# A change to a kernel

A Trainium2 kernel in raw Bass. Each change is traced through the code before it is run; then its result is given, and at the end why.

## The inputs

From the reference program:

~~~python
D_MODEL = 1024
BATCH = 1
SEQ = 2048
DEPTH = 2
GRID_W = 64
CTX_LEN = 256
D_MIX = 1024
FOUR_GROUPS = 4
FOUR_DIM = 64
D_FOUR = FOUR_GROUPS * FOUR_DIM
NA_HEADS = 6
NA_HEAD_DIM = 64
D_NA = NA_HEADS * NA_HEAD_DIM
NA_KH = 8
NA_KW = 16
GLA_HEADS = 4
GLA_DK = 48
GLA_DV = 96
D_GLA_K = GLA_HEADS * GLA_DK
D_GLA_V = GLA_HEADS * GLA_DV
GLA_RANK = 16
GLA_TAU = 16.0
GLA_CHUNK = 64
ROPE_BASE = 10000.0
EPS = 1e-6
IN_SIZES = (D_FOUR, D_FOUR, D_NA, D_NA, D_NA, D_NA, D_GLA_K, D_GLA_K, D_GLA_V, D_GLA_V, GLA_RANK, GLA_RANK)
D_IN = sum(IN_SIZES)
IN_SPLITS = tuple(int(s) for s in np.cumsum(IN_SIZES)[:-1])
_first_inputs = first_inputs
_narrow_inputs = first_inputs
DEPTH_2 = 1
N_HEADS = 8
HEAD_DIM = 64
ATTN_WIDTH = N_HEADS * HEAD_DIM
DILATIONS = ((128, 1), (512, 4), (2048, 16))
BLK = 128
ROPE_THETA = 10000.0
GMLP_GROUPS = 4
GMLP_WIDTH = D_MODEL // 2
GMLP_GROUP_DIM = GMLP_WIDTH // GMLP_GROUPS
CHUNK = 128
IN_COLS = 4 * ATTN_WIDTH + 3 * GMLP_WIDTH
def setup_inputs(seed=0):
    out = dict(first_inputs(seed))
    for name, value in second_inputs(seed + 1).items():
        if name != "x":
            out[name + "_2"] = value
    return out
def setup_inputs(seed=0):
    import zlib
    import numpy as np
    out = dict(_drawn_inputs(seed))
    spreads = {}
    factors = {'ctx': 3.016,
     'q_norm_2': 8.0,
     'k_norm_2': 8.0,
     'ln_v_g_2': 5.587,
     'ln_v_b_2': 6.109,
     'b_spatial_2': 2.918,
     'g_ple_2': 2.861,
     'b_ple_gate_2': 2.991}
    for name, (base, spread) in spreads.items():
        noise = np.random.default_rng([zlib.crc32(name.encode()), seed]).standard_normal(out[name].shape)
        drawn = base * np.exp(spread * noise) if base else spread * noise
        out[name] = __import__('jax').numpy.asarray(drawn.astype(out[name].dtype))
    for name, factor in factors.items():
        out[name] = (out[name] * factor).astype(out[name].dtype)
    return out
~~~

## The kernel

This version passes the check below. Parts that the changes do not touch are left out, as marked.

~~~python
import math
import numpy as np
import concourse.bass as bass
from concourse import mybir
from contextlib import contextmanager
F32 = mybir.dt.float32
F32R = mybir.dt.float32r
I32 = mybir.dt.int32
ALU = mybir.AluOpType
ACT = mybir.ActivationFunctionType
AX = mybir.AxisListType
D = 1024
KC = D // 128
LX, LC = 2048, 256
LT = LX + LC
NT = LT // 128
NX = LX // 128
DEPTH = 2
EPS = 1e-6
D_FOUR, D_NA, D_GK, D_GV = 256, 384, 192, 384
# ... lines 21 to 24 left out
GH, GDK, GDV, RANK, CH = 4, 48, 96, 16, 64
NCH = LT // CH
CM = 12
TM = 1024 + D_NA + D_GV
# ... lines 29 to 35 left out
class Phase:
    def __init__(self, nc, name):
        self.nc, self.name = nc, name
    def sb(self, name, shape, dt=F32):
        return self.nc.alloc_sbuf_tensor(f"{self.name}_{name}", list(shape), dt)
    def ps(self, name, shape=(128, 512)):
        return self.nc.alloc_psum_tensor(f"{self.name}_{name}", list(shape), F32)
    def sem(self, name):
        return self.nc.alloc_semaphore(f"{self.name}_{name}")
class Split:
    def __init__(self, alloc, name, shape):
        self.hi, self.lo = alloc(f"{name}_hi", shape, F32R), alloc(f"{name}_lo", shape, F32R)
# ... lines 48 to 55 left out
def phase(nc, name):
    with nc.cleanup_on_exit():
        yield Phase(nc, name)
def bcast_rows(row_ap, n, parts=128):
    return row_ap.rearrange("(a n) -> a n", a=1).to_broadcast([parts, n])
class FirstTokens:
    def __init__(self, P, nc, area, src, eps):
        self.nc, self.eps = nc, eps
        self.xb = [x.rearrange("p (t d) -> p t d", t=2) for x in (area[:, 0:2 * D], area[:, 2 * D:4 * D])]
        self.ss = P.sb("ss", [128, 2, 4])
        self.x_in = [P.sem(f"x_in{j}") for j in range(3)]
        self.ss_ok, self.xn_ok = P.sem("ss_ok"), P.sem("xn_ok")
        self.src = src
    def load(self, sp, h):
        g, t = h // 2, 4 * (h // 2 % 4) + 2 * (h % 2)
        sp.dma_start(self.xb[h % 3], self.src(g).rearrange("(t p) d -> p t d", p=128)[:, t:t + 2, :]).then_inc(self.x_in[h % 3], 16)
    def squares(self, act, h, out):
# ... lines 73 to 76 left out
        act.activation(self.ss[:, h % 2, 2:4], self.ss[:, h % 2, 0:2], ACT.Sqrt, scale=1.0 / D, bias=self.eps[:, 0:1]).then_inc(self.ss_ok, 1)
# ... lines 78 to 85 left out
def ada_phase(nc, io, keep, tokens):
    with phase(nc, "ada") as P:
# ... lines 88 to 96 left out
        c_in, b_in, c_ok, rows_ok, cols_ok, mm_ok = [P.sem(s) for s in ("c_in", "b_in", "c_ok", "rows_ok", "cols_ok", "mm_ok")]
        wv = io["w_ada"].rearrange("l (k p) n -> l k p n", p=128)
        with nc.Block() as block:
            @block.sync
            def _(sp):
                sp.dma_start(cs[:, :, :], io["cT"]).then_inc(c_in, 16)
# ... lines 103 to 106 left out
                for r in range(2):
                    sp.dma_start(brow[r:r + 1, :], io["b_ada"][0:1, 0:2 * D]).then_inc(b_in, 16)
                sp.dma_start(nw[:, :], io["norm_wT"][0:1, :, :].rearrange("a p k -> p (a k)")).then_inc(b_in, 16)
            @block.scalar
            def _(act):
                act.wait_ge(c_in, 16)
# ... lines 113 to 130 left out
            def _(dve):
# ... lines 132 to 134 left out
                dve.wait_ge(b_in, 48)
# ... lines 136 to 146 left out
def rank_rows(io):
    flat = io["branch"].rearrange("a t c -> (a t c)")
    return flat[4 * 128 * LT:4 * 128 * LT + 2 * RANK * LT].rearrange("(d r t) -> d r t", d=2, t=LT)
def decay_sums(io, hh, d):
    flat = io["branch"].rearrange("a t c -> (a t c)")
    return flat[0:4 * 128 * LT].rearrange("(x p t) -> x p t", p=128, t=LT)[2 * hh + d, :, :]
class Rotation:
    def __init__(self, P, nc, io, tables, chunks):
        self.nc, self.io, self.chunks = nc, io, chunks
        self.cs, self.sn = tables[:, 0:LX], tables[:, LX:2 * LX]
        self.perm = P.sb("perm", [128, 128])
        (self.perm_in, self.table_in, self.rot_mm, self.rot_ok) = [P.sem(n) for n in (
            "perm_in", "table_in", "rot_mm", "rot_ok")]
        self.rank_out = [P.sem(f"rank_out{j}") for j in range(2)]
    def plan(self, blocks, bank):
        self.bank = bank
        self.at = {n: r for r, n in enumerate(n for n, (c, a, b) in enumerate(blocks) if c in self.chunks and a < LX)}
        self.rank = {n: r for r, n in enumerate(n for n, (c, a, b) in enumerate(blocks) if c == self.chunks[0])}
    def load(self, sp):
        sp.dma_start(self.perm[:, :], self.io["rope_perm"]).then_inc(self.perm_in, 16)
        for x, t in enumerate((self.cs, self.sn)):
            sp.dma_start(t, self.io["rope_cs"][:, x, :]).then_inc(self.table_in, 16)
    def store_ranks(self, sp, n, a, b, z):
        r = self.rank[n]
        for d in range(2):
            sp.dma_start(rank_rows(self.io)[d, :, a:b], z[64 * d + GDK:64 * d + GDK + RANK, 0:b - a]).then_inc(self.rank_out[r % 2], 16)
    def turn(self, pe, n, z):
        r = self.at[n]
# ... lines 175 to 178 left out
        self.nc.tensor.matmul(self.bank[r % 2][:, :], self.perm[:, :], z[:, :], start=True, stop=True).then_inc(self.rot_mm, 1)
    def dve(self, dve, n, a, z):
        nc, r = self.nc, self.at[n]
        t = self.bank[r % 2]
# ... lines 183 to 188 left out
        nc.vector.tensor_tensor(t[:, :], t[:, :], self.sn[:, a:a + 512], ALU.mult)
        dve.drain()
        nc.vector.tensor_tensor(z[:, :], z[:, :], t[:, :], ALU.add).then_inc(self.rot_ok, 1)
# ... lines 192 to 198 stand in the diff
        self.acc = area[:, 1536:2560].rearrange("p (s n) -> p s n", s=2)
        self.ones = P.sb("mones", [128, 1])
        self.pick = P.sb("mpick", [128, 2, 2])
        self.brow = area[0:2, 2560:3072]
        self.grow = area[0:2, 3072:3584]
        self.bt = area[64:64 + 2 * KC, 2560:2560 + 128]
        self.bc = P.sb("mbc", [128, 2 * KC])
        self.nw = P.sb("mnw", [128, KC])
        self.sums = P.ps("msums", (128, 1024))
        self.cols, self.rows = self.sums[:, 0:512], self.sums[:, 512:1024]
        self.w_in = [P.sem(f"mw_in{j}") for j in range(3)]
        (self.w_used, self.one_ok, self.b_in, self.col_in, self.acc_ok, self.red_mm, self.row_ok, self.g_out) = [P.sem(n) for n in (
            "mw_used", "mone_ok", "mb_in", "mcol_in", "macc_ok", "mred_mm", "mrow_ok", "mg_out")]
    def pool(self, pool):
        io, D2 = self.io, 2 * D
# ... lines 214 to 216 left out
        for j, (l, c0) in enumerate(self.chunks):
            if j < self.NG:
                if j >= 1:
                    pool.wait_ge(self.row_ok, j)
                    pool.dma_start(gate_rows(io, self.chunks[j - 1][0])[:, self.chunks[j - 1][1] - D2:self.chunks[j - 1][1] - D2 + 512],
                                   self.grow[:, :]).then_inc(self.g_out, 16)
                for r in range(2):
                    pool.dma_start(self.brow[r:r + 1, :], io["b_ada"][l:l + 1, c0:c0 + 512]).then_inc(self.b_in, 16)
# ... lines 225 to 229 left out
            if j == self.NG:
                pool.wait_ge(self.row_ok, self.NG)
                pool.dma_start(gate_rows(io, 1)[:, 512:D], self.grow[:, :]).then_inc(self.g_out, 16)
        pool.wait_ge(self.g_out, 16 * self.NG)
# ... lines 234 to 260 left out
    def step(self, dve, j, k):
        nc, i = self.nc, KC * j + k
        if k == 0 and j >= 1:
            dve.wait_ge(self.red_mm, j)
        dve.wait_ge(self.w_in[i % 3], 16 * (i // 3 + 1))
        for s in range(2):
            if k == 0:
                last = nc.vector.tensor_scalar(self.acc[:, s, :], self.w[i % 3][:, :], self.keep["cs"][:, k, s:s + 1], None, ALU.mult)
            else:
                last = nc.vector.scalar_tensor_tensor(self.acc[:, s, :], self.w[i % 3][:, :], self.keep["cs"][:, k, s:s + 1],
                                                      self.acc[:, s, :], ALU.mult, ALU.add)
        last.then_inc(self.w_used, 1)
        if k == KC - 1:
            dve.drain().then_inc(self.acc_ok, 1)
        else:
            dve.drain()
    def row(self, dve, j):
        dve.wait_ge(self.red_mm, j + 1)
        dve.wait_ge(self.b_in, 32 * (j + 1))
        if j >= 1:
            dve.wait_ge(self.g_out, 16 * j)
        self.nc.vector.tensor_tensor(self.grow[:, :], self.rows[0:2, :], self.brow[:, :], ALU.add).then_inc(self.row_ok, 1)
    def reduced(self, n):
        j, p = (n - self.start) // self.period - 1, (n - self.start) % self.period
# ... lines 285 to 295 stand in the diff
        nc.vector.tensor_copy(bc[:, :], self.cols[:, 4 * KC:6 * KC])
        dve.drain()
        for s in range(2):
# ... lines 299 to 303 left out
def norm_transpose(P, nc, src, hT, ident, eps, groups, scale_of, shift_of, ahead=None, normed=False):
# ... lines 305 to 309 left out
    tp = [P.ps(f"ntp{b}") for b in range(4)]
# ... lines 311 to 319 left out
    with nc.Block() as block:
# ... lines 321 to 346 left out
        def _(act):
            for g, n in enumerate(groups):
# ... lines 349 to 355 left out
                act.activation(ss[:, g % 2, 4:4 + n], ss[:, g % 2, 0:n], ACT.Sqrt,
                               scale=1.0 / D, bias=eps[:, 0:1]).then_inc(ss_ok, 1)
# ... lines 358 to 412 left out
def norm_project_cm(P, nc, tokens, hT, ident, scale_of, shift_of, normed, ahead, w, dst, ends, area, rotation, mod=None):
# ... lines 414 to 434 left out
    with nc.Block() as block:
        @block.sync
        def _(sp):
# ... lines 438 to 441 left out
            def load(c):
                if c >= 2:
                    sp.wait_ge(w_ok, c - 1)
                sp.dma_start(raw[c % 2][:, :, :], w(c)).then_inc(w_in[c % 2], 16)
# ... lines 446 to 452 left out
            def store(n):
                c, a, b = blocks[n]
                if n in rotation.at:
                    sp.wait_ge(rotation.rot_ok, rotation.at[n] + 1)
# ... lines 457 to 459 left out
            for n, (c, a, b) in enumerate(blocks):
# ... lines 461 to 466 left out
                elif n == first[c] and c + 1 == NC:
                    sp.wait_ge(rotation.rot_ok, len(rotation.at))
# ... lines 469 to 596 left out
        def _(act):
            def evac(h):
                for kk in (1, 3):
# ... lines 600 to 602 left out
                    for j in range(2):
                        k = 2 * kk + j
                        act.activation(tm[1 + kk // 2][:, j, :], tp[1][:, 256 * j:256 * (j + 1)], ACT.Identity, scale=scale_of(k, h // 2), bias=shift_of(k, h // 2))
                    act.drain().then_inc(tp_act, 1)
                    act.activation(hT.hi[:, 2 * kk:2 * kk + 2, cols(h)], tm[1 + kk // 2], ACT.Copy).then_inc(hi_act, 1)
                    if kk == 1 and not normed and 1 <= h < NH - 1:
                        tokens.squares(act, h + 1, mod.sums)
# ... lines 610 to 619 left out
class FirstChunk:
    def __init__(self, P, src, width):
        self.raw = P.sb("traw", [128, KC, 512])
        self.w_in = P.sem("tw_in")
        self.src, self.width = src, width
    def load(self, sp):
        sp.dma_start(self.raw[:, :, 0:self.width], self.src).then_inc(self.w_in, 16)
# ... lines 627 to 675 stand in the diff
        act.activation(s, s, ACT.Exp, scale=-1.0)
        act.drain()
        act.activation(s, s, ACT.Ln, bias=1.0).then_inc(self.ln_ok, 1)
    def dve(self, dve, u):
        hh, d, a, w = self.place(u)
# ... lines 681 to 690 left out
def project_tm(P, nc, hT, first, w, dst, widths, funcs, tiles, heads=None, spatial=None, decays=None):
    n_chunks, width = len(funcs), max(widths)
    at = [sum(tiles[:c]) for c in range(n_chunks + 1)]
# ... lines 694 to 696 left out
    acc = [P.ps(f"tacc{b}") for b in range(3)]
# ... lines 698 to 700 left out
    units = {n: u for u, n in enumerate(at[c] + t for c in range(n_chunks) if funcs[c] is None for t in range(tiles[c]))}
    mm_ok, ev = [P.sem(s) for s in ("tmm_ok", "tev")]
    with nc.Block() as block:
        @block.sync
        def _(sp):
# ... lines 706 to 710 left out
            def load(c):
                sp.wait_ge(lo_dve, KC // 2 * c)
                sp.wait_ge(lo_pool, KC // 2 * c)
                sp.dma_start(raw[:, :, 0:widths[c]], w(c)).then_inc(w_in, 16)
# ... lines 715 to 734 left out
        def _(pe):
            for c in range(n_chunks):
                for t in range(tiles[c]):
# ... lines 738 to 748 left out
                    pe.drain().then_inc(mm_ok, 1) if t == tiles[c] - 1 else last.then_inc(mm_ok, 1)
# ... lines 750 to 808 left out
class Neighbourhood:
    def __init__(self, P, last):
        self.last = last
        self.q = P.sb("q", [128, 3, LX if last else LT])
        self.kk = P.sb("k", [128, 3, LT])
        self.t2 = P.sb("t2", [128, NA_H, 15, GRID])
        self.ti = P.sb("ti", [128, NA_H, 9 * GRID + LC])
        self.cmask = P.sb("cmask", [128, GRID])
        self.pad = P.sb("pad", [90, 128])
        self.q_in, self.k_in, self.pad_ok, self.pad_in, self.pad_out, self.t_in, self.z_ok = [P.sem(s) for s in (
            "q_in", "k_in", "pad_ok", "pad_in", "pad_out", "t_in", "tz_ok")]
# ... lines 820 to 825 left out
    def load_tokens(self, eng, io):
        eng.dma_start(self.q[:, :, :], io["zcm"][2:5, :, 0:LX if self.last else LT].rearrange("c p t -> p c t")).then_inc(self.q_in, 16)
        eng.dma_start(self.kk[:, :, :], io["zcm"][5:8, :, :].rearrange("c p t -> p c t")).then_inc(self.k_in, 16)
# ... lines 829 to 839 left out
    def scale(self, nc, pool):
        pool.wait_ge(self.z_ok, 1)
        pool.wait_ge(self.q_in, 16)
        for c in range(3):
            nc.gpsimd.tensor_scalar(self.q[:, c, :], self.q[:, c, :], NA_D ** -0.5, None, ALU.mult)
    def bias(self, nc, dve):
# ... lines 846 to 857 left out
def fourier_phase(nc, l, io, keep, na):
    with phase(nc, f"four{l}") as P:
# ... lines 860 to 880 left out
        with nc.Block() as block:
            @block.sync
            def _(sp):
                sp.dma_start(dch[:, :, :, :], io["dft_ch"]).then_inc(w_in, 16)
                sp.dma_start(wf[:, :, :], io["w_four"][l:l + 1, :, :, :].rearrange("a p k n -> p (a k) n")).then_inc(w_in, 16)
                sp.dma_start(fx[:, :, 0:LF], io["zcm"][0:2, :, 0:LF].rearrange("c p t -> p c t")).then_inc(fx_in, 16)
# ... lines 887 to 962 left out
            def _(dve):
# ... lines 964 to 969 left out
                na.bias(nc, dve)
# ... lines 971 to 976 left out
            def _(act):
                for t in range(1, NAB, 2):
                    act.wait_ge(ab_mm, t + 1)
                    act.activation(ab[:, t, :], acc[3][:, :], ACT.Copy).then_inc(ab_act, 1)
                for t in range(N2):
                    act.wait_ge(y_mm, t + 1)
# ... lines 983 to 989 stand in the diff
        s_sb = [P.sb(f"s{j}", [128, 832]) for j in range(3)]
        pt = [P.sb(f"pt{j}", [128, 2, 7, 128]) for j in range(2)]
# ... lines 992 to 994 left out
        o = [P.sb(f"o{j}", [128, D_NA]) for j in range(2)]
        sp_ps = [P.ps(f"sp{j}", (128, 1024)) for j in range(2)]
        tpa, tpb = P.ps("tpa"), P.ps("tpb")
        ops, otp = P.ps("ops"), P.ps("otp")
        (v_in, s_mm, m_ok, e_ok, ta_mm, tb_mm, ta_ev, tb_ev, pv_mm, ot_ev, back_mm, pz_ok, o_ev) = [P.sem(s) for s in (
            "v_in", "s_mm", "m_ok", "e_ok", "ta_mm", "tb_mm", "ta_ev", "tb_ev", "pv_mm", "ot_ev", "back_mm", "pz_ok", "o_ev")]
        o_out = [P.sem(f"o_out{j}") for j in range(2)]
        tiles = []
        for i in range(ROWS // 2):
            w0 = min(max(2 * i - 4, 0), ROWS - KH)
            inner = 2 <= i < ROWS // 2 - 2
            tiles.append((128 * i, w0, 9 if inner else 8, w0 - 2 * i + 7, inner))
        for i in range(0 if na.last else LC // 128):
            tiles.append((LX + 128 * i, 0, 0, 0, False))
        units = [(i, h) for i in range(len(tiles)) for h in range(NA_H)]
# ... lines 1010 to 1012 left out
        def key_tiles(i):
            _, w0, nr, _, _ = tiles[i]
# ... lines 1015 to 1020 left out
        with nc.Block() as block:
            @block.sync
# ... lines 1023 to 1028 stand in the diff
                    sp.wait_ge(o_out[j], 16 * (len(tiles) // 2))
            @block.tensor
            def _(pe):
                def score_pair(p):
                    i, c = units[2 * p][0], units[2 * p][1] // 2
                    tok, w0, nr, _, _ = tiles[i]
# ... lines 1035 to 1038 left out
                    for a, b, k0 in spans:
                        for h in range(2):
                            last = nc.tensor.matmul(sp_ps[h][:, a:b], q[64 * h:64 * h + 64, c, tok:tok + 128],
                                                    kk[64 * h:64 * h + 64, c, k0:k0 + b - a], start=True, stop=True)
# ... lines 1043 to 1078 left out
                pe.wait_ge(na.k_in, 16)
                score_pair(0)
                for p in range(NP + 2):
# ... lines 1082 to 1087 left out
                    if p == 1:
                        pe.wait_ge(v_in, 16)
# ... lines 1090 to 1095 left out
            def _(dve):
                def softmax_max(n):
# ... lines 1098 to 1103 left out
                    ps, ss, m = sp_ps[h % 2], s_sb[n % 3], st[:, i % 2, h, :]
# ... lines 1105 to 1108 left out
                    if nr:
                        bias = t2[:, h, b0:b0 + nr, :].rearrange("p r c -> p (r c)")
# ... lines 1111 to 1147 left out
            def _(act):
                def exps(n):
                    i, h = units[n]
                    w = tiles[i][2] * GRID + 256
# ... lines 1152 to 1155 left out
                    act.activation(s_sb[n % 3][:, 0:w], s_sb[n % 3][:, 0:w], ACT.Exp, scale=-1.0, bias=m[:, 1:2],
# ... lines 1157 to 1163 left out
                for n in range(NU):
# ... lines 1165 to 1171 left out
                    ks = key_tiles(units[n][0])
                    last = act.activation(pt[n // 2 % 2][:, n % 2, 4:6, :], tpb[:, 0:256].rearrange("p (a b) -> p a b", b=128), ACT.Copy)
                    if ks[-1][2] == 64:
# ... lines 1175 to 1181 stand in the diff
    fwd = list(range(LX // CH, NCH)) + list(range(LX // CH))
    order = [fwd, list(range(NCH - 1, LX // CH - 1, -1)) + list(range(LX // CH - 1, -1, -1))]
    KG = (NT + 3) // 4
    with phase(nc, f"gla{l}") as P:
# ... lines 1186 to 1194 stand in the diff
        eb = P.sb("eb", [128, 2, 2, NCH])
        S = P.sb("S", [128, 2, NCH, GDV])
        at = P.sb("at", [128, 2, 2, CH])
        asum = [P.sb(f"asum{j}", [128, 2, 128]) for j in range(2)]
        o = [P.sb(f"o{j}", [128, 2 * GDV]) for j in range(2)]
        bank = [P.ps(f"bank{n}") for n in range(8)]
        aps = [[bank[2 * j + h] for h in range(2)] for j in range(2)]
        ops = [bank[4], bank[5]]
        ups = [[bank[b] for b in pair] for pair in ((6, 7), (0, 1), (2, 3), (4, 5), (6, 7), (6, 7), (6, 7))]
        back_bank = lambda hh, j: bank[6 + j % 2 if hh else 4 + j % 4]
        UB = 5
        batches = [range(s0, min(s0 + UB, NCH - 1)) for s0 in range(0, NCH - 1, UB)]
        NB = len(batches)
        NS = NCH - 1
        tiles = [n for j in range(NX // 2) for n in (NX // 2 - 1 - j, NX // 2 + j)]
# ... lines 1210 to 1237 stand in the diff
                        sp.wait_ge(m["o_ok"], NO)
                        wo.load(sp, l, io)
                    sp.wait_ge(m["o_ok"], g + 1)
# ... lines 1241 to 1245 left out
            def _(pe):
# ... lines 1247 to 1255 left out
                            last = nc.tensor.transpose(back_bank(hh, j)[:, (t - 4 * g) * 128:(t - 4 * g + 1) * 128],
                                                       ke[hh][d][:, t * 128:(t + 1) * 128], keep["ident"][:, :])
                        last.then_inc(m["kt_mm"], 1)
# ... lines 1259 to 1265 stand in the diff
                        pe.wait_ge(m["o_ok"], NO)
                    if i == 4:
                        pe.wait_ge(m["s_ok"], NS * hh + batches[0][-1] + 1)
                    elif i > 4:
                        pe.wait_ge(m["s_ok"], NS * hh + batches[i - 1][-1] + 1)
                    for s in batches[i]:
                        for d in range(2):
                            c = order[d][s]
                            p0 = 64 * (c % 2)
                            for h in range(2):
                                last = nc.tensor.matmul(ups[i][c % 2][64 * h:64 * h + 64, (s - batches[i][0]) * GDV:(s - batches[i][0] + 1) * GDV],
                                                        kt[d][p0:p0 + 64, c // 2, 64 * h:64 * h + 64],
                                                        v[p0:p0 + 64, c // 2, (2 * hh + h) * GDV:(2 * hh + h + 1) * GDV], start=True, stop=True)
                    last.then_inc(m["u_mm"], 1)
                def products(g):
                    hh, n = g // NO, tiles[g % NO]
# ... lines 1282 to 1285 left out
                    for d in range(2):
                        for x in range(2):
                            for h in range(2):
                                cc = h ^ x
                                c = 2 * n + cc
                                last = nc.tensor.matmul(aps[g % 2][h][64 * cc:64 * cc + 64, d * CH:(d + 1) * CH],
                                                        kd[hh][d][64 * h:64 * h + 64, c * CH:(c + 1) * CH],
                                                        qd[hh][d][64 * h:64 * h + 64, c * CH:(c + 1) * CH], start=True, stop=True)
                    last.then_inc(m["a_mm"], 1)
                def outputs(g):
# ... lines 1296 to 1304 left out
                    for d in range(2):
                        for x in range(2):
                            for h in range(2):
                                cc = h ^ x
# ... lines 1309 to 1332 left out
            def _(dve):
                def keys_decayed(hh, d):
                    dve.wait_ge(m["exp_k"], 2 * hh + d + 1)
                    dve.wait_ge(k_in[hh], 16)
# ... lines 1337 to 1342 left out
                def queries_decayed(hh, d):
                    dve.wait_ge(m["exp_q"], 2 * hh + d + 1)
                    dve.wait_ge(q_in[hh], 16)
                    nc.vector.tensor_tensor(qd[hh][d][:, 0:LQ], q[hh][:, 0:LQ], qd[hh][d][:, 0:LQ], ALU.mult).then_inc(m["qd_ok"], 1)
# ... lines 1347 to 1383 left out
                dve.wait_ge(m["cst_in"], 32)
# ... lines 1385 to 1394 left out
            def _(act):
                def exp_keys(hh, d):
                    act.wait_ge(b_in[hh][d], 16)
# ... lines 1398 to 1401 left out
                    act.activation(kd[hh][d][:, :], qd[hh][d][:, :], ACT.Exp, scale=-1.0 / 16).then_inc(m["exp_k"], 1)
                def exp_queries(hh, d):
                    act.drain()
                    act.activation(qd[hh][d][:, 0:LQ], qd[hh][d][:, 0:LQ], ACT.Exp, scale=1.0 / 16, bias=ls[:, 0:1]).then_inc(m["exp_q"], 1)
# ... lines 1406 to 1412 left out
                def values_out(g):
# ... lines 1414 to 1416 left out
                    for h in range(2):
                        last = act.activation(o[g % 2][:, h * GDV:(h + 1) * GDV], ops[h][:, 0:GDV], ACT.Copy)
# ... lines 1419 to 1429 left out
                for n in range(NO):
                    if n == 6:
                        keys_out(1, 0)
                    elif n == 8:
                        keys_out(1, 1)
# ... lines 1435 to 1443 stand in the diff
        for k in range(KC):
            sp.dma_start(self.raw[k], io["w_out"][l:l + 1, k * 128:(k + 1) * 128, :].rearrange("a p n -> p (a n)")).then_inc(self.raw_in[k], 16)
def normed_rows(io, t):
    return io["z2"][t * 128:(t + 1) * 128, D:2 * D] if t < NX else io["z2"][(t - NX) * 128:(t - NX + 1) * 128, 2 * D:3 * D]
def out_phase(nc, l, io, keep, wo):
    NO = NX if l == DEPTH - 1 else NT
# ... lines 1450 to 1454 left out
    with phase(nc, f"out{l}") as P:
        raw, raw_in = wo.raw, wo.raw_in
        w = Split(P.sb, "w", [128, KC, D])
        gate = P.sb("gate", [128, 2, D])
        gw = P.sb("gw", [128, GH, GDV])
# ... lines 1460 to 1464 left out
        sq = P.sb("sq", [128, GH, GDV])
        ss = P.sb("ss", [128, 2, 2, GH])
# ... lines 1467 to 1483 left out
        with nc.Block() as block:
            @block.sync
            def _(sp):
                for t in range(NO):
# ... lines 1488 to 1492 left out
                    sp.dma_start(gt[t % 2][:, :], io["ztm"][rows, 0:D]).then_inc(ld[t % 2], 16)
# ... lines 1494 to 1497 left out
                    if t == 0:
                        for h in range(GH):
                            sp.dma_start(gw[:, h, :], io["gla_norm_w"][l:l + 1, :].to_broadcast([128, GDV])).then_inc(gw_in, 16)
# ... lines 1501 to 1521 left out
            def _(dve):
                def mixed(t):
# ... lines 1524 to 1531 left out
                    if t == 0:
                        dve.wait_ge(gw_in, 16 * GH)
# ... lines 1534 to 1603 left out
            def _(act):
                def root(t):
                    act.wait_ge(ss_ok, t + 1)
                    act.activation(ss[:, t % 2, 1, :], ss[:, t % 2, 0, :], ACT.Sqrt, scale=1.0 / GDV, bias=keep["eps"][:, 0:1]).then_inc(sr_ok, 1)
                def rms(t):
# ... lines 1609 to 1613 left out
                    act.activation(ns[:, t % 2, 1:2], ns[:, t % 2, 0:1], ACT.Sqrt, scale=1.0 / D, bias=keep["eps"][:, 0:1]).then_inc(rms_ok, 1)
                def squared(t):
# ... lines 1616 to 1618 left out
                    act.activation(nb[:, t % 2, 1:2], nb[:, t % 2, 0:1], ACT.Sqrt, scale=1.0 / D, bias=keep["eps"][:, 0:1]).then_inc(sq_ok, 1)
                def scaled(t):
# ... lines 1621 to 1623 left out
                    act.activation(xn[t % 2][:, :], x[t % NXB][:, :], ACT.Identity, scale=nb[:, t % 2, 1:2]).then_inc(xn_ok, 1)
# ... lines 1625 to 1673 left out
class HeadNormRope:
    def __init__(self, P, nc, io, keep):
        self.nc, self.io, self.keep = nc, io, keep
        self.pos_i = P.sb("pos", [128, NX], I32)
        self.pos_f = P.sb("posf", [128, NX])
        self.inv = P.sb("inv", [128, 32])
        self.ang = P.sb("ang", [128, NX, 32])
        self.trn = P.sb("trn", [128, NX, 32])
        self.sc = P.sb("sc", [128, 2, NX, 32])
        self.wqk = P.sb("wqk", [128, 2, HD])
        self.x = [P.sb(f"x{j}", [128, HB, HD]) for j in range(2)]
        self.sq = [P.sb(f"sq{j}", [128, HB, HD]) for j in range(2)]
        self.pr = P.sb("pr", [128, 2, HB, 32])
        self.pp = P.sb("pp", [128, 2, HB, 32])
        self.ss = P.sb("ss", [128, 2, 2, HB])
        (self.cst_in, self.red_ok, self.sc_ok, self.sq_ok, self.ss_ok, self.sr_ok, self.n_ok, self.y_dve, self.y_pool,
         self.pp_ok) = [P.sem(s) for s in ("cst_in", "red_ok", "sc_ok", "sq_ok", "ss_ok", "sr_ok", "n_ok", "y_dve",
                                           "y_pool", "pp_ok")]
    def load(self, sp):
        io = self.io
        for dst, src in ((self.pos_i[:, :], io["positions"]), (self.inv[:, :], bcast_rows(io["inv_freq"], 32)),
                         (self.wqk[:, 0, :], bcast_rows(io["q_norm"], HD)), (self.wqk[:, 1, :], bcast_rows(io["k_norm"], HD))):
            sp.dma_start(dst, src).then_inc(self.cst_in, 16)
# ... lines 1697 to 1700 left out
    def tables_dve(self, dve):
# ... lines 1702 to 1709 left out
        dve.wait_ge(self.cst_in, 64)
# ... lines 1711 to 1737 left out
    def act(self, act, u, bank):
# ... lines 1739 to 1741 left out
        act.activation(self.sq[j][:, :, :].rearrange("p h d -> p (h d)"), bank[:, :], ACT.Square).then_inc(self.sq_ok, 1)
        act.wait_ge(self.ss_ok, u + 1)
        act.activation(self.ss[:, j, 1, :], self.ss[:, j, 0, :], ACT.Sqrt, scale=1.0 / HD,
                       bias=self.keep["eps"][:, 0:1]).then_inc(self.sr_ok, 1)
# ... lines 1746 to 1783 left out
class SpatialNorm:
    def __init__(self, P, nc, io, keep):
        self.nc, self.io, self.keep = nc, io, keep
        self.g, self.b = P.sb("lg", [128, 512]), P.sb("lb", [128, 512])
        self.bn = P.sb("bn", [128, 6])
        self.mv = P.sb("mv", [128, 2, 4])
        self.cst_in, self.sd_ok, self.sr_ok, self.v_ok = [P.sem(s) for s in ("ln_in", "sd_ok", "ln_sr", "v_ok")]
    def load(self, sp):
        sp.dma_start(self.g[:, :], bcast_rows(self.io["ln_v_g"], 512)).then_inc(self.cst_in, 16)
        sp.dma_start(self.b[:, :], bcast_rows(self.io["ln_v_b"], 512)).then_inc(self.cst_in, 16)
    def act(self, act, t):
        mv = self.mv[:, t % 2, :]
        act.wait_ge(self.sd_ok, t + 1)
        act.activation(mv[:, 2:3], mv[:, 1:2], ACT.Sqrt, bias=self.keep["eps"][:, 0:1]).then_inc(self.sr_ok, 1)
    def dve(self, dve, t, v, ev, n):
        vec, mv = self.nc.vector, self.mv[:, t % 2, :]
        dve.wait_ge(ev, n)
        if t == 0:
            dve.wait_ge(self.cst_in, 32)
# ... lines 1803 to 1816 left out
class FinalWeights:
    def __init__(self, P):
        self.wo = Split(P.sb, "wo", [128, KC, D])
        self.raw_in = [P.sem(f"raw_in{j}") for j in range(2)]
        self.hi_ok, self.lo_ok, self.plain_in = P.sem("hi_ok"), P.sem("lo_ok"), P.sem("plain_in")
    def load(self, sp, io, raw, k):
        if k >= 2:
            sp.wait_ge(self.lo_ok, k - 1)
        sp.dma_start(raw[k % 2][:, :], io["w_out2"][k * 128:(k + 1) * 128, :]).then_inc(self.raw_in[k % 2], 16)
# ... lines 1826 to 1832 left out
    def split(self, nc, pool, raw, k):
        pool.wait_ge(self.raw_in[k % 2], 16 * (k // 2 + 1))
        nc.gpsimd.tensor_copy(self.wo.hi[:, k, :], raw[k % 2][:, :]).then_inc(self.hi_ok, 1)
        pool.wait_ge(self.hi_ok, k + 1)
        nc.gpsimd.tensor_tensor(self.wo.lo[:, k, :], raw[k % 2][:, :], self.wo.hi[:, k, :].bitcast(F32), ALU.subtract).then_inc(self.lo_ok, 1)
def branch_phase(nc, io, keep, fw):
# ... lines 1839 to 1847 left out
    with phase(nc, "br") as P:
# ... lines 1849 to 1885 left out
        with nc.Block() as block:
# ... lines 1887 to 2033 left out
            def _(act):
# ... lines 2035 to 2042 left out
                def exps(s):
# ... lines 2044 to 2046 left out
                    for a in range(2):
                        for h in range(2):
                            c = 512 + 4 * (s % 2) + 2 * a + h
                            last = act.activation(s_sb[s % 2][:, a, h, c0:256], s_sb[s % 2][:, a, h, c0:256], ACT.Exp, scale=-1.0,
                                                  bias=o[n % 3][:, c:c + 1], accum_out=o[n % 3][:, c + 8:c + 9])
# ... lines 2052 to 2071 left out
def mixed_phase(nc, io, keep, fw):
    with phase(nc, "mo") as P:
        wo = fw.wo
# ... lines 2075 to 2087 left out
        (cst_in, wsT_mm, wsT_ok, ed_ok, ex_ok, sg_mm, sg_ev, mx_ok, t_mm, hi_act, t_ev, o_mm, h_ok, sq_ok) = [P.sem(n) for n in (
# ... lines 2089 to 2095 left out
        with nc.Block() as block:
            @block.sync
            def _(sp):
                def load(t):
                    if t >= 3:
                        sp.wait_ge(mx_ok, t - 2)
                    sp.dma_start(z[t % 3][:, :, :].rearrange("p a b -> p (a b)"), io["z2"][rows(t), 1536:WB]).then_inc(ldz[t % 3], 16)
                    sp.dma_start(ob[t % 3][:, :, :], io["branch"][:, rows(t), :].rearrange("b p c -> p b c")).then_inc(ldo[t % 3], 16)
                sp.dma_start(ws[:, :, :], io["w_spatial"].rearrange("g t s -> t g s")).then_inc(cst_in, 16)
                sp.dma_start(tril[:, :], io["tril"]).then_inc(cst_in, 16)
                sp.dma_start(bs[:, :], io["b_spatial"]).then_inc(cst_in, 16)
# ... lines 2107 to 2130 left out
            def _(pe):
# ... lines 2132 to 2155 left out
                pe.wait_ge(cst_in, 16 * NCST)
# ... lines 2157 to 2267 left out
def last_phase(nc, io, keep, fw):
    with phase(nc, "fin") as P:
# ... lines 2270 to 2283 left out
        (cst_in, rs_ok, r_ok, w_hi, w_dve, w_pool, hn_ok, t_mm, p_mm, hi_act, t_ev, g_mm, pl_mm, gb_ok, sg_ok, out_ok) = [P.sem(n) for n in (
# ... lines 2285 to 2291 left out
        with nc.Block() as block:
            @block.sync
            def _(sp):
                def load(t):
                    if t >= 4:
                        sp.wait_ge(out[t % 4], 16 * (t // 4))
                    sp.dma_start(h[t % 4][:, :], io["xres"][rows(t), :]).then_inc(ldh[t % 4], 16)
                    if t >= 2:
                        sp.wait_ge(p_mm, t - 1)
                    sp.dma_start(pl[t % 2][:, :], io["p2"][rows(t), :]).then_inc(ldp[t % 2], 16)
                sp.dma_start(gp[:, :], io["g_ple_T"]).then_inc(cst_in, 16)
                sp.dma_start(bg[:, :], bcast_rows(io["b_ple_gate"], D)).then_inc(cst_in, 16)
# ... lines 2304 to 2316 left out
            def _(pe):
# ... lines 2318 to 2330 left out
                for t in range(NX):
# ... lines 2332 to 2341 left out
                    last.then_inc(g_mm, 1)
# ... lines 2343 to 2352 left out
            def _(dve):
# ... lines 2354 to 2359 left out
                def take(t):
                    dve.wait_ge(p_mm, t + 1)
                    dve.wait_ge(t_mm, t + 1)
                    if t >= 2:
                        dve.wait_ge(g_mm, t - 1)
# ... lines 2365 to 2376 left out
                def gated(t):
                    dve.wait_ge(g_mm, t + 1)
# ... lines 2379 to 2393 left out
                dve.wait_ge(cst_in, 32)
# ... lines 2395 to 2410 left out
            def _(act):
                def take(t):
                    act.wait_ge(p_mm, t + 1)
                    if t >= 2:
                        act.wait_ge(g_mm, t - 1)
# ... lines 2416 to 2418 left out
                    if t == 0:
                        act.wait_ge(cst_in, 32)
# ... lines 2421 to 2427 left out
                act.activation(fw.ss[:, 1, :], fw.ss[:, 0, :], ACT.Sqrt, scale=1.0 / D, bias=keep["eps"][:, 0:1]).then_inc(rs_ok, 1)
# ... lines 2429 to 2436 left out
def second_block(nc, io, keep):
# ... lines 2438 to 2458 left out
    with phase(nc, "fw") as P:
        fw = FinalWeights(P)
        branch_phase(nc, io, keep, fw)
        with phase(nc, "fg") as G:
# ... lines 2463 to 2465 left out
def first_layer(nc, l, io, keep):
    last = l == DEPTH - 1
    xin = (lambda g: io["x"] if g < 4 else io["ctx"]) if l == 0 else (lambda g: io["z2"][0:LX, D:2 * D] if g < 4 else io["z2"][0:LC, 2 * D:3 * D])
    with phase(nc, f"tw{l}") as W:
# ... lines 2470 to 2474 left out
        with nc.cleanup_on_exit():
            hT = Split(nc.alloc_sbuf_tensor, f"hT_{l}", [128, KC, LT])
            with phase(nc, f"cm{l}") as P:
                order = [0, 1, 8, 9, 10, 11, 2, 3, 4, 5, 6, 7]
                ends = [LX if last and c in (0, 1, 2, 3, 4, 9) else LT for c in order]
                late = P.sb("area", [128, 3584])
                norm_project_cm(P, nc, tokens, hT, keep["ident"],
                                lambda k, g: keep["scale"][:, k, g // 4:g // 4 + 1],
                                lambda k, g: keep["shift"][:, k, g // 4:g // 4 + 1], l > 0, first.load,
                                lambda c: io["w_cm"][l * CM + order[c], :, :, :], lambda c, a, b: io["zcm"][order[c], :, a:b], ends, [area, late],
                                Rotation(P, nc, io, area, (2, 3, 4, 5)), None if last else Modulation(P, nc, io, keep, late))
            with phase(nc, f"tm{l}") as P:
                tiles = [NX if last else NT] * 2 + [NT] * 2
# ... lines 2488 to 2501 stand in the diff
        "eps": nc.alloc_sbuf_tensor("eps", [128, 1], F32),
        "cs": nc.alloc_sbuf_tensor("cs", [128, KC, 2], F32),
        "shift": nc.alloc_sbuf_tensor("shift", [128, KC, 2], F32),
        "scale": nc.alloc_sbuf_tensor("scale", [128, KC, 2], F32),
    }
    with phase(nc, "start") as P:
# ... lines 2508 to 2520 left out
def laid_out(a):
    f = lambda n: np.ascontiguousarray(a[n])
    sizes = (256, 256, 384, 384, 384, 384, 192, 192, 384, 384, 16, 16)
    at = np.cumsum((0,) + sizes)
    w = f("w_in")
    fx, fg, nq, nk, nv, ng, gq, gk, gv, gg, zf, zb = (w[:, :, at[i]:at[i + 1]] for i in range(12))
    def heads_padded(t, n=GH):
        out = np.zeros(t.shape[:-1] + (n, 64), t.dtype)
        out[..., :GDK] = t.reshape(t.shape[:-1] + (n, GDK))
# ... lines 2530 to 2533 left out
    def chunks(t, m):
        L = t.shape[0]
        return np.ascontiguousarray(t.reshape(L, KC, 128, -1, m).transpose(0, 3, 2, 1, 4).reshape(-1, 128, KC, m))
    wa = np.zeros((DEPTH, 64, 256), np.float32)
    wa[:, 0:RANK] = heads_padded(f("w_alpha_fwd"))
    wa[:, 32:32 + RANK] = heads_padded(f("w_alpha_bwd"))
    ba = np.stack([heads_padded(f("b_alpha_fwd")), heads_padded(f("b_alpha_bwd"))], 1)
    ba = ba.reshape(DEPTH, 4, 128).transpose(0, 2, 1)
# ... lines 2542 to 2611 left out
    io = {n: nc.dram_tensor(f"in_{n}", v.shape, mybir.dt.from_np(v.dtype), kind="ExternalInput").ap()
          for n, v in arrays.items()}
# ... lines 2614 to 2616 left out
        io[n] = nc.dram_tensor(f"scr_{n}", s, F32, kind="ExternalOutput" if n in debug else "Internal").ap()
# ... lines 2618 to 2627 left out
~~~

## The check

Each version is built for the chip and then run in the instruction-level simulator with its race detector on. The run must end, and the outputs must be finite and agree with the reference within bounds. A version can fail by a data race, a semaphore race, a deadlock, NaN or inf, wrong values, a read of memory that it has not written, or a refusal by the build. The simulator fills memory that was never written with NaN and refuses most reads of bytes that still belong to an earlier tile. The race detector takes semaphore waits and drains, with what follows from them, as order. Queue order serves between TensorE's matmuls and transposes, except in the row-tile case below; on another engine it does not order a compute instruction's write after an earlier compute instruction's read, whatever the distance. It also counts as data races, when nothing orders them, two engines on one PSUM bank and 32-partition quadrant, reads included; two matmuls from different row tiles of one tiling mode into one bank and quadrant; and two Pool instructions in which different Q7 cores both read or both write the same 16 partitions, the cores being counted from each operand's start partition. A wait on an engine's compute instruction covers its earlier compute instructions. Most reads of SBUF or PSUM bytes last written under another tensor's name are refused, padding included.

## Change 1, to the kernel above

~~~diff
--- before.py
+++ after.py
@@ -192,7 +192,7 @@
 class Modulation:
     def __init__(self, P, nc, io, keep, area):
         self.nc, self.io, self.keep = nc, io, keep
-        self.start, self.period = 9, 6
+        self.start, self.period = 26, 4
         self.chunks = [(0, 2 * D), (0, 2 * D + 512), (1, 2 * D), (1, 2 * D + 512)] + [(1, n * 512) for n in range(4)]
         self.NG = 4
         self.w = [area[:, j * 512:(j + 1) * 512] for j in range(3)]
@@ -285,11 +285,11 @@
         return j if p == 1 and 0 <= j < len(self.chunks) else None
     def dve(self, dve, n):
         j, p = (n - self.start) // self.period, (n - self.start) % self.period
-        if p == 2 and 1 <= j <= self.NG:
+        if p == 1 and 1 <= j <= self.NG:
             self.row(dve, j - 1)
-        if 0 <= j < len(self.chunks) and p >= 2:
-            self.step(dve, j, 2 * p - 4)
-            self.step(dve, j, 2 * p - 3)
+        if 0 <= j < len(self.chunks) and p >= 1:
+            for k in range(3 * p - 3, min(3 * p, KC)):
+                self.step(dve, j, k)
     def columns(self, dve):
         nc, bc = self.nc, self.bc
         dve.wait_ge(self.red_mm, len(self.chunks))
@@ -627,49 +627,53 @@
 class DecaySums:
     def __init__(self, P, nc, l, io, tiles):
         self.nc, self.l, self.io = nc, l, io
-        self.z, self.wa, self.ba = P.sb("dz", [64, 512]), P.sb("dwa", [64, 256]), P.sb("dba", [128, 4])
+        self.z, self.wa, self.ba = P.sb("dz", [128, 512]), P.sb("dwa", [128, 128]), P.sb("dba", [128, 4])
         self.start, self.g, self.s = P.sb("dstart", [128, 512]), P.sb("dg", [128, 512]), P.sb("ds", [128, 512])
-        self.bank = P.ps("dbank")
+        self.bank = [P.ps(f"dbank{j}") for j in range(4)]
         (self.c_in, self.z_in, self.g_mm, self.g_ev, self.ln_ok, self.b_ok, self.b_out) = [P.sem(n) for n in (
             "dc_in", "dz_in", "dg_mm", "dg_ev", "dln_ok", "db_ok", "db_out")]
-        self.at = {sum(tiles[:c]) + 3 * j: 5 * c + j for c in range(4) for j in range(5)}
+        self.at = {sum(tiles[:c]) + 3 * j + 1: 5 * c + j for c in range(4) for j in range(5)}
     def place(self, u):
         a = 512 * (u // 4)
         return u // 2 % 2, u % 2, a, min(512, LT - a)
     def ranks(self, sp, seg):
         a, w = 512 * seg, min(512, LT - 512 * seg)
         if seg:
-            sp.wait_ge(self.g_mm, 4 * seg)
-        for d in range(2):
-            sp.dma_start(self.z[32 * d:32 * d + RANK, 0:w], rank_rows(self.io)[d, :, a:a + w]).then_inc(self.z_in, 16)
+            sp.wait_ge(self.g_mm, seg)
+        for j in range(4):
+            sp.dma_start(self.z[32 * j:32 * j + RANK, 0:w], rank_rows(self.io)[j % 2, :, a:a + w]).then_inc(self.z_in, 16)
     def load(self, sp):
         l, io = self.l, self.io
-        sp.dma_start(self.wa[:, :], io["w_alpha"][l:l + 1, :, :].rearrange("a p n -> p (a n)")).then_inc(self.c_in, 16)
+        self.ranks(sp, 0)
+        for hh in range(2):
+            sp.dma_start(self.wa[64 * hh:64 * hh + 64, :], io["w_alpha"][l:l + 1, :, hh * 128:(hh + 1) * 128].rearrange("a p n -> p (a n)")).then_inc(self.c_in, 16)
         sp.dma_start(self.ba[:, :], io["b_alpha"][l:l + 1, :, :].rearrange("a p n -> p (a n)")).then_inc(self.c_in, 16)
         sp.dma_start(self.start[:, :], io["chunk_start"][:, 0:512]).then_inc(self.c_in, 16)
-        self.ranks(sp, 0)
     def store(self, sp, u):
         hh, d, a, w = self.place(u)
         sp.wait_ge(self.b_ok, u + 1)
         sp.dma_start(decay_sums(self.io, hh, d)[:, a:a + w], self.g[:, 0:w]).then_inc(self.b_out, 16)
-        if u % 4 == 3 and u < 19:
+        if u % 4 == 0 and u < 16:
             self.ranks(sp, u // 4 + 1)
     def pe(self, pe, u):
-        hh, d, a, w = self.place(u)
+        if u % 4:
+            return
         if u == 0:
-            pe.wait_ge(self.c_in, 48)
+            pe.wait_ge(self.c_in, 64)
         else:
             pe.wait_ge(self.g_ev, u)
-        pe.wait_ge(self.z_in, 32 * (u // 4 + 1))
-        self.nc.tensor.matmul(self.bank[:, 0:w], self.wa[32 * d:32 * d + RANK, hh * 128:(hh + 1) * 128],
-                              self.z[32 * d:32 * d + RANK, 0:w], start=True, stop=True).then_inc(self.g_mm, 1)
+        pe.wait_ge(self.z_in, 64 * (u // 4 + 1))
+        w = self.place(u)[3]
+        for j in range(4):
+            last = self.nc.tensor.matmul(self.bank[j][:, 0:w], self.wa[32 * j:32 * j + RANK, :], self.z[32 * j:32 * j + RANK, 0:w], start=True, stop=True)
+        last.then_inc(self.g_mm, 1)
     def act(self, act, u):
         hh, d, a, w = self.place(u)
         g, s = self.g[:, 0:w], self.s[:, 0:w]
-        act.wait_ge(self.g_mm, u + 1)
+        act.wait_ge(self.g_mm, u // 4 + 1)
         if u:
             act.wait_ge(self.b_out, 16 * u)
-        act.activation(g, self.bank[:, 0:w], ACT.Identity, bias=self.ba[:, 2 * d + hh:2 * d + hh + 1]).then_inc(self.g_ev, 1)
+        act.activation(g, self.bank[u % 4][:, 0:w], ACT.Identity, bias=self.ba[:, 2 * d + hh:2 * d + hh + 1]).then_inc(self.g_ev, 1)
         act.drain()
         act.activation(s, g, ACT.Abs)
         act.drain()
@@ -983,7 +987,7 @@
                     if t >= 4:
                         act.wait_ge(y_out[t % 4], 16 * (t // 4))
                     act.activation(yo[t % 4][:, :], acc[4 + t % 2][:, :], ACT.Copy).then_inc(y_ev, 1)
-def neighbourhood_phase(nc, l, io, keep, na):
+def neighbourhood_phase(nc, l, io, keep, na, pre):
     with phase(nc, f"na{l}") as P:
         q, kk, t2, ti = na.q, na.kk, na.t2, na.ti
         v = P.sb("v", [128, NT, D_NA])
@@ -1023,6 +1027,8 @@
             def _(sp):
                 sp.dma_start(v[:, :, :], io["ztm"][:, 1024:1024 + D_NA].rearrange("(t p) c -> p t c", p=128)).then_inc(v_in, 16)
                 for i, t in enumerate(tiles):
+                    if i == 2:
+                        pre.load(sp, io)
                     sp.wait_ge(o_ev, i + 1)
                     sp.dma_start(io["mix"][t[0]:t[0] + 128, 256:640], o[i % 2][:, :]).then_inc(o_out[i % 2], 16)
                 for j in range(2):
@@ -1175,7 +1181,7 @@
                         last = act.activation(pt[n // 2 % 2][0:64, n % 2, 6, :], tpb[0:64, 256:384], ACT.Copy)
                     last.then_inc(tb_ev, 1)
                 values_out(NP - 1)
-def gla_phase(nc, l, io, keep, wo):
+def gla_phase(nc, l, io, keep, wo, pre):
     last_layer = l == DEPTH - 1
     NO = NX if last_layer else NT
     LQ = LX if last_layer else LT
@@ -1186,9 +1192,10 @@
         mask = P.sb("mask", [128, 2, CH], I32)
         ls = P.sb("ls", [128, 1])
         q = [P.sb(f"q{j}", [128, LT]) for j in range(2)]
-        k = [P.sb(f"k{j}", [128, LT]) for j in range(2)]
-        v = P.sb("v", [128, NT, GH * GDV])
-        qd = [wo.buf[0:2], [P.sb(f"qd1{d}", [128, LT]) for d in range(2)]]
+        pre.beside(P)
+        k = [pre.k, P.sb("k1", [128, LT])]
+        v = pre.v
+        qd = [pre.sums, [P.sb(f"qd1{d}", [128, LT]) for d in range(2)]]
         kd = [wo.buf[2:4], [P.sb(f"kd1{d}", [128, LT]) for d in range(2)]]
         kt = [P.sb(f"kt{d}", [128, NT, 128]) for d in range(2)]
         ke = [kd[1], [P.sb(f"ke{d}", [128, LT]) for d in range(2)]]
@@ -1210,28 +1217,25 @@
         tiles = (list(range(NX, NT)) if NO == NT else []) + tiles
         def steps_needed(n):
             return max(order[0].index(2 * n + 1), order[1].index(2 * n))
-        names = ("cst_in", "v_in",
+        names = ("cst_in",
                  "ls_ok", "exp_q", "exp_k", "qd_ok", "kte_ok", "kt_mm", "kt_ev", "u_mm", "s_ok", "a_mm", "a_ok", "o_mm", "o_ok")
         m = {n: P.sem(n) for n in names}
-        b_in = [[P.sem(f"b{hh}{d}_in") for d in range(2)] for hh in range(2)]
-        q_in, k_in = [[P.sem(f"{n}{hh}_in") for hh in range(2)] for n in ("q", "k")]
+        b_in = [pre.sums_in, [P.sem(f"b1{d}_in") for d in range(2)]]
+        q_in, k_in = [P.sem(f"q{hh}_in") for hh in range(2)], [pre.keys_in, P.sem("k1_in")]
         o_out = [P.sem(f"o_out{j}") for j in range(2)]
         def group(g):
             return range(4 * g, min(4 * g + 4, NT))
         with nc.Block() as block:
             @block.sync
             def _(sp):
-                for hh in range(2):
-                    sp.dma_start(qd[hh][0][:, :], decay_sums(io, hh, 0)).then_inc(b_in[hh][0], 16)
-                    sp.dma_start(k[hh][:, :], io["zcm"][10 + hh, :, :]).then_inc(k_in[hh], 16)
-                    sp.dma_start(qd[hh][1][:, :], decay_sums(io, hh, 1)).then_inc(b_in[hh][1], 16)
-                    if hh == 0:
-                        sp.dma_start(v[:, :, :], io["ztm"][:, 1024 + D_NA:TM].rearrange("(t p) c -> p t c", p=128)).then_inc(m["v_in"], 16)
-                    sp.dma_start(q[hh][:, 0:LQ], io["zcm"][8 + hh, :, 0:LQ]).then_inc(q_in[hh], 16)
-                    if hh == 0:
-                        for cc in range(2):
-                            sp.dma_start(mask[64 * cc:64 * cc + 64, :, :],
-                                         io["gla_mask"][64 * cc:64 * cc + 64, :, 64 * cc:64 * cc + 64]).then_inc(m["cst_in"], 16)
+                sp.dma_start(q[0][:, 0:LQ], io["zcm"][8, :, 0:LQ]).then_inc(q_in[0], 16)
+                for cc in range(2):
+                    sp.dma_start(mask[64 * cc:64 * cc + 64, :, :],
+                                 io["gla_mask"][64 * cc:64 * cc + 64, :, 64 * cc:64 * cc + 64]).then_inc(m["cst_in"], 16)
+                sp.dma_start(qd[1][0][:, :], decay_sums(io, 1, 0)).then_inc(b_in[1][0], 16)
+                sp.dma_start(k[1][:, :], io["zcm"][11, :, :]).then_inc(k_in[1], 16)
+                sp.dma_start(qd[1][1][:, :], decay_sums(io, 1, 1)).then_inc(b_in[1][1], 16)
+                sp.dma_start(q[1][:, 0:LQ], io["zcm"][9, :, 0:LQ]).then_inc(q_in[1], 16)
                 for g in range(2 * NO):
                     hh, n = g // NO, tiles[g % NO]
                     if g == NO:
@@ -1259,7 +1263,7 @@
                 def states(hh, i):
                     if i == 0:
                         pe.wait_ge(m["kt_ev"], KG * 2 * (hh + 1))
-                        pe.wait_ge(m["v_in"], 16)
+                        pe.wait_ge(pre.values_in, 16)
                     if hh and i == 1:
                         pe.wait_ge(m["a_ok"], NO)
                     if hh and i == 3:
@@ -1435,9 +1439,27 @@
                     values_out(n)
                 for n in range(NO):
                     values_out(NO + n)
+class LinearInputs:
+    def __init__(self, P, nc):
+        self.sums_in = [P.sem(f"sums{d}_in") for d in range(2)]
+        self.keys_in, self.values_in = P.sem("keys_in"), P.sem("values_in")
+        self.nc = nc
+    def place(self, P):
+        self.sums = self.behind(P, "sums")
+        self.k, self.v = self.beside(P)
+    def behind(self, P, name):
+        return [self.nc.alloc_sbuf_tensor(f"{P.name}_{name}{d}", [128, LT], F32, side="right") for d in range(2)]
+    def beside(self, P):
+        return (self.nc.alloc_sbuf_tensor(f"{P.name}_k0", [128, LT], F32, side="right"),
+                self.nc.alloc_sbuf_tensor(f"{P.name}_v", [128, NT, GH * GDV], F32, side="right"))
+    def load(self, sp, io):
+        sp.dma_start(self.sums[0][:, :], decay_sums(io, 0, 0)).then_inc(self.sums_in[0], 16)
+        sp.dma_start(self.k[:, :], io["zcm"][10, :, :]).then_inc(self.keys_in, 16)
+        sp.dma_start(self.sums[1][:, :], decay_sums(io, 0, 1)).then_inc(self.sums_in[1], 16)
+        sp.dma_start(self.v[:, :, :], io["ztm"][:, 1024 + D_NA:TM].rearrange("(t p) c -> p t c", p=128)).then_inc(self.values_in, 16)
 class OutputWeights:
-    def __init__(self, P):
-        self.buf = [P.sb(f"buf{j}", [128, LT]) for j in range(4)]
+    def __init__(self, P, pre):
+        self.buf = pre.behind(P, "buf") + [P.sb(f"buf{j}", [128, LT]) for j in (2, 3)]
         self.raw = [self.buf[k // 2][:, (k % 2) * D:(k % 2 + 1) * D] for k in range(KC)]
         self.raw_in = [P.sem(f"raw_in{k}") for k in range(KC)]
     def load(self, sp, l, io):
@@ -2488,14 +2510,17 @@
                 project_tm(P, nc, hT, first, lambda c: io["w_gate" if c < 2 else "w_val"][l * 2 + c % 2, :, :, :],
                            lambda c, t: io["ztm"][t * 128:(t + 1) * 128, (c * 512 if c < 2 else 256 + c * 384):(c * 512 + 512 if c < 2 else 640 + c * 384)],
                            [512, 512, 384, 384], [ACT.Silu] * 2 + [ACT.Copy] * 2, tiles, decays=DecaySums(P, nc, l, io, tiles))
-    with phase(nc, f"nain{l}") as P:
-        na = Neighbourhood(P, last)
-        fourier_phase(nc, l, io, keep, na)
-        neighbourhood_phase(nc, l, io, keep, na)
-    with phase(nc, f"wo{l}") as P:
-        wo = OutputWeights(P)
-        gla_phase(nc, l, io, keep, wo)
-        out_phase(nc, l, io, keep, wo)
+    with phase(nc, f"pre{l}") as Q:
+        pre = LinearInputs(Q, nc)
+        with phase(nc, f"nain{l}") as P:
+            na = Neighbourhood(P, last)
+            fourier_phase(nc, l, io, keep, na)
+            pre.place(P)
+            neighbourhood_phase(nc, l, io, keep, na, pre)
+        with phase(nc, f"wo{l}") as P:
+            wo = OutputWeights(P, pre)
+            gla_phase(nc, l, io, keep, wo, pre)
+            out_phase(nc, l, io, keep, wo)
 def program(nc, io):
     keep = {
         "ident": nc.alloc_sbuf_tensor("ident", [128, 128], F32),
~~~

### Trace

1. Hunks in order.
- Modulation constants: start 9 to 26, period 6 to 4.
- Modulation.dve: row at p == 1, up to three steps per visit (`w`, `acc`, `red_mm`, `row_ok`).
- DecaySums: z and wa widen to 128 partitions, bank becomes four PSUM tensors, `g_mm` counts per segment, `z_in` 64 per segment, `c_in` 64, `at` shifted by 1.
- neighbourhood_phase: takes `pre`, calls `pre.load` at i == 2.
- gla_phase: qd[0], k[0], v come from `pre`; b_in[0], k_in[0], v_in become `pre` semaphores.
- LinearInputs: new class, right-side allocations.
- OutputWeights: buf 0 and 1 from `pre.behind`.
- first_layer: phase `pre{l}` encloses both phases.

2. Modulation trips. With 12 chunks of LT = 2304, five blocks of up to 512 columns each give 60 blocks, n = 0..59, on layer 0. For j = 0, n = 27, 28, 29 have p = 1, 2, 3, and `range(3 * p - 3, min(3 * p, KC))` gives 0-2, 3-5, 6-7: all eight k once. For j = 7 the steps are at n = 55, 56, 57. `reduced` gives j = 7 when (n - 26)//4 = 8 and p = 1, at n = 59, the last block. So `columns`, waiting for `red_mm` 8, is satisfied.

3. Can row and reduce at one n deadlock? Chunk 0 is reduced at n = 31; `self.row(dve, 0)` also runs at n = 31 and waits `red_mm` 1. The reduction needs `acc_ok` 1, incremented by the drain after k = 7 at n = 29. DVE therefore owes PE nothing of Modulation at n = 31. The place of the two calls inside block n is left out; on the printed lines, PE's reduction rests on earlier DVE work. Row still precedes the next chunk's first step, and that step waits `red_mm` j before overwriting `acc`. Rotation blocks are chunks 2 to 5, n up to 28 for a < LX, so no rotation meets a reduction.

4. Modulation buffers: `late` is used for weights and accumulators as before, but later. `i = KC * j + k` keeps its order, so `w_in` 16*(i//3+1) and one `w_used` per step still match. Row j waits `g_out` 16*j, met by the Pool DMA in its iteration j, which needs `row_ok` j. Row j-1 comes before the steps of chunk j on DVE, so this chain advances.

5. DecaySums indices. u % 4 = 2*hh + d by `return u // 2 % 2, u % 2`. The matmul for j uses wa[32j:32j+16]: wa[64hh + 32d] holds rows 32d of w_alpha, columns hh*128 onward, the same operand as formerly. z[32j] holds rank row j % 2 = d. The act reads bank[u % 4]. The pairing agrees for u = 0, 7 (seg 1, hh 1, d 1, bank 3) and 19 (seg 4, a = 2048, w = 256, bank 3). Bytes read are exactly the 16 rows the DMA writes; wa is wholly loaded by two 64-row copies.

6. DecaySums counts. `c_in`: two wa, ba, start make 64, the value awaited. `z_in`: four DMAs make 64 per segment; segment s waits 64*(s+1). `ranks(1)` comes at store 0 after `g_mm` 1, and the PE increment that gives it followed `z_in` 64, so increments of two segments do not mix. u = 12 gives `ranks(4)`; u = 16 gives none. Total 5 segments, 320. Matmuls at u = 4 wait `g_ev` 4, so all four banks have been read before rewriting.

7. Does the single increment cover four matmuls in different row tiles? The Trainium skill's TensorE page says matmuls start and complete in program order, so the last one's increment stands for all. Is there a row-tile bank conflict? j writes bank j always, one row tile per bank, across segments as well. Start partitions 0, 32, 64, 96 are the legal tile rows on that page. PSUM: 3 `tacc` + 4 `dbank` = 7 banks in printed allocations, of 8.

8. Unit timing: offsets 1, 4, 7, 10, 13 within a chunk of 16 or 18 tiles, all distinct, twenty units. The act's `b_out` 16*u still depends only on store u-1, and `ranks` in store waits for a count already reached when `b_ok` u+1 holds. No cycle appears. The bodies in project_tm that use `at` are left out.

9. Space in the neighbourhood phase, bytes per partition on layer 0, which is the larger. q and kk 27648 each, t2 6*15*64*4 = 23040, ti 6*832*4 = 19968, cmask 256, pad 512: 99072. v 27648, s_sb 9984, pt 14336, o 3072: 55040. Right side: sums 18432, k0 9216, v 27648: 55296. Sum 209408; keep adds about 740, giving 210148. The usable size is about 212992 (208 KiB), leaving some 2840 for the allocations in left-out lines 992 to 994. Statistics and small transposed tiles are all that could stand there; the total cannot be formed exactly.

10. Space in gla: buf 0 and 1 moved sides, k0 and v are re-reserved, qd[0] is pre.sums. The sum of all allocations is the same as before, near 209200.

11. Do the old handles still point at reserved bytes? In nain the right side receives sums0, sums1, k0, v. nain exits; wo receives buf0, buf1 on the right, and gla `pre.beside(P)` k0, v, equal shapes in equal order from the same base. So pre.sums lies under buf0 and buf1, pre.k under gla k0, pre.v under gla v. Nothing else lands there; buf2, buf3, q, k1 are on the left.

12. Names: bytes of sums, k, v are written by DMA under the nain names and read under those same handles by exp_keys, keys_decayed and the state matmuls. In-place query exponentials also write the sums name. `wo.load` writes under buf names, read by out_phase through `wo.raw`, so the name under which bytes were last written matches each reader. Tensor names nain0_k0, gla0_k0, gla0_k1, na0_v, gla0_v do not collide.

13. Is the weight load ordered after the uses of sums? sp at g == NO waits `o_ok` NO, after every head-pair-0 output; qd[0] and kd[0] are finished. The same wait stood before.

14. Do the prefetch DMAs survive the phase end? They go out at i == 2 on sp; semaphores belong to `pre{l}`, which closes only after out_phase. gla waits sums 16, keys 16, values 16, one DMA each. The v wait at `states` i == 0 is `pre.values_in`, ahead of all PE reads of v. DRAM sources were written in the cm and tm phases, closed before. The target bytes belonged to fourier, whose block had ended when `place` ran.

15. Remaining gla loads: q[0], mask halves (32), sums of hh 1, k[1], q[1], each on its own semaphore with the awaited values. All former loads are accounted for.

16. No fault follows from the printed lines. The riskiest access is exp_keys reading pre.sums through a handle whose phase has closed; `act.wait_ge(b_in[hh][d], 16)` together with the identical right-side order in `behind` and `beside` closes it. The remaining doubt is the narrow space margin of step 9. The forecast is a pass.

Verdict before the run: it passes the check (chance of passing: 80 in 100).

### Result

The version passed the check. It also gave the right result on a Trainium2 chip.

## Why change 1 passed

A near version read memory that it had not written, or went out of bounds:

~~~text
RuntimeError: Attempt to read data for sbuf tensor wo0_buf0 (id: 90) accessed memory that's potentially conflicting with
  - nain0_sums0 (line 1448, 
~~~

From that version to this one:

~~~diff
--- before.py
+++ after.py
@@ -1193,8 +1193,8 @@
         ls = P.sb("ls", [128, 1])
         q = [P.sb(f"q{j}", [128, LT]) for j in range(2)]
-        pre.place_rest(P)
+        pre.beside(P)
         k = [pre.k, P.sb("k1", [128, LT])]
         v = pre.v
-        qd = [wo.buf[0:2], [P.sb(f"qd1{d}", [128, LT]) for d in range(2)]]
+        qd = [pre.sums, [P.sb(f"qd1{d}", [128, LT]) for d in range(2)]]
         kd = [wo.buf[2:4], [P.sb(f"kd1{d}", [128, LT]) for d in range(2)]]
         kt = [P.sb(f"kt{d}", [128, NT, 128]) for d in range(2)]
@@ -1446,10 +1446,11 @@
         self.nc = nc
     def place(self, P):
-        right = lambda name, shape: self.nc.alloc_sbuf_tensor(f"{P.name}_{name}", shape, F32, side="right")
-        self.sums = [right(f"sums{d}", [128, LT]) for d in range(2)]
-        self.place_rest(P)
-    def place_rest(self, P):
-        right = lambda name, shape: self.nc.alloc_sbuf_tensor(f"{P.name}_{name}", shape, F32, side="right")
-        self.k, self.v = right("k0", [128, LT]), right("v", [128, NT, GH * GDV])
+        self.sums = self.behind(P, "sums")
+        self.k, self.v = self.beside(P)
+    def behind(self, P, name):
+        return [self.nc.alloc_sbuf_tensor(f"{P.name}_{name}{d}", [128, LT], F32, side="right") for d in range(2)]
+    def beside(self, P):
+        return (self.nc.alloc_sbuf_tensor(f"{P.name}_k0", [128, LT], F32, side="right"),
+                self.nc.alloc_sbuf_tensor(f"{P.name}_v", [128, NT, GH * GDV], F32, side="right"))
     def load(self, sp, io):
         sp.dma_start(self.sums[0][:, :], decay_sums(io, 0, 0)).then_inc(self.sums_in[0], 16)
@@ -1458,7 +1459,6 @@
         sp.dma_start(self.v[:, :, :], io["ztm"][:, 1024 + D_NA:TM].rearrange("(t p) c -> p t c", p=128)).then_inc(self.values_in, 16)
 class OutputWeights:
-    def __init__(self, P):
-        self.buf = [P.nc.alloc_sbuf_tensor(f"{P.name}_buf{j}", [128, LT], F32, side="right") if j < 2 else P.sb(f"buf{j}", [128, LT])
-                    for j in range(4)]
+    def __init__(self, P, pre):
+        self.buf = pre.behind(P, "buf") + [P.sb(f"buf{j}", [128, LT]) for j in (2, 3)]
         self.raw = [self.buf[k // 2][:, (k % 2) * D:(k % 2 + 1) * D] for k in range(KC)]
         self.raw_in = [P.sem(f"raw_in{k}") for k in range(KC)]
@@ -2519,5 +2519,5 @@
             neighbourhood_phase(nc, l, io, keep, na, pre)
         with phase(nc, f"wo{l}") as P:
-            wo = OutputWeights(P)
+            wo = OutputWeights(P, pre)
             gla_phase(nc, l, io, keep, wo, pre)
             out_phase(nc, l, io, keep, wo)
~~~

The easiest place to break is head pair 0's decay sums. `LinearInputs.load` fills them by DMA as `self.sums`, allocated in `nain0` as `nain0_sums0` and `nain0_sums1`. `OutputWeights` later lays `wo0_buf0` and `wo0_buf1` over the same right-side bytes.

The check's text decides the case: most reads of SBUF or PSUM bytes last written under another tensor's name are refused. The line that keeps to it is `qd = [pre.sums, ...`, so `exp_keys` reads under the writer's name.

The near version had `qd = [wo.buf[0:2], ...`. Its message names exactly this pair: a read for `wo0_buf0` conflicting with `nain0_sums0`. The refused read is likely the first `exp_keys`, whose source is `qd[hh][d][:, :]`. The right-side order was the same there, so the address was presumably right and only the name was wrong.

The second hunk matters the same way. The near `place_rest` rebound `self.k, self.v` to new tensors in the gla phase, after the DMA had written under the `nain0` names. `pre.beside(P)` now only reserves the space: its return value is dropped, and `pre.k` and `pre.v` keep the written handles. A refusal over k or v was not run; the message stops at the sums.

The weights stay consistent: `wo.load` writes, and `out_phase` reads, through `wo.raw`.

The trace in hindsight. The forecast was right. Step 12 decided it: it matched each writer's tensor name with each reader's. Step 11 supplied the address aliasing that step 12 needs.

Step 16 already speaks of a read of `pre.sums`, so it is incomplete rather than false where it says the wait "together with the identical right-side order" "closes it". The near version's shown differences leave both in place, and it was refused because its `qd` read through `wo.buf`. What closes it is `qd = [pre.sums, ...`, the name match of step 12.

The other counts hold on recount, among them 209408 bytes in step 9 and `z_in` 320 in step 6. Steps 3 and 8 rested on left-out bodies. Step 9 guessed what the left-out allocations hold. The pass settles that the space margin sufficed and that no deadlock arose there.

To carry over. When a prefetch fills a buffer in one phase and a later phase lays another tensor over the same bytes, check that the later reads use the handle the DMA wrote. An equal address and a correct semaphore wait do not satisfy this check.
